# A change to a kernel

A Trainium2 kernel in raw Bass. Each change is traced through the code before it is run; then its result is given, and at the end why.

## The inputs

From the reference program:

~~~python
D_MODEL = 1024
BATCH = 1
SEQ = 256
DEPTH = 2
PLE_DIM = 256
D_FF = 2816
EPS = 1e-6
Q_BLOCK = 128
MLA_HEADS = 8
MLA_Q_LORA = 384
MLA_KV_LORA = 256
MLA_NOPE = 64
MLA_ROPE = 32
MLA_V = 64
MLA_QK = MLA_NOPE + MLA_ROPE
ROPE_THETA = 10000.0
GDN_HEADS = 4
GDN_DK = 128
GDN_DV = 128
GDN_CONV = 4
GDN_CHUNK = 64
GDN_KW = GDN_HEADS * GDN_DK
GDN_VW = GDN_HEADS * GDN_DV
GDN_CONV_CH = 2 * GDN_KW + GDN_VW
DSA_HEADS = 8
DSA_KV_HEADS = 2
DSA_HEAD_DIM = 128
IDX_HEADS = 8
IDX_DIM = 64
DSA_TOPK = 256
EVEN_IN = MLA_Q_LORA + MLA_KV_LORA + MLA_ROPE + GDN_CONV_CH + GDN_VW + 2 * GDN_HEADS
EVEN_OUT = MLA_HEADS * MLA_V + GDN_VW
ODD_IN = DSA_HEADS * DSA_HEAD_DIM + 2 * DSA_KV_HEADS * DSA_HEAD_DIM + IDX_HEADS * IDX_DIM + IDX_DIM + IDX_HEADS
ODD_OUT = DSA_HEADS * DSA_HEAD_DIM
DEPTH_2 = 1
CHUNK = 64
D_A = D_MODEL
CONV_A = 3
D_B = D_MODEL
LRU_HEADS = 16
LRU_BW = D_B // LRU_HEADS
CONV_B = 4
LRU_C = 8.0
D_C = D_MODEL
RWKV_HEAD = 64
RWKV_HEADS = D_C // RWKV_HEAD
def setup_inputs(seed=0):
    out = dict(first_inputs(seed))
    for name, value in second_inputs(seed + 1).items():
        if name != "x":
            out[name + "_2"] = value
    return out
def setup_inputs(seed=0):
    import zlib
    import numpy as np
    out = dict(_drawn_inputs(seed))
    spreads = {}
    factors = {'ln_ffn1': 2.765,
     'mla_q_a_norm': 7.411,
     'mla_kv_a_norm': 5.783,
     'mla_q_norm': 6.294,
     'mla_k_norm': 6.507,
     'gdn_out_norm': 3.519,
     'dsa_q_norm': 24.041,
     'dsa_k_norm': 23.803,
     'dsa_kidx_norm': 10.585,
     'ln_ffn2': 3.251,
     'ln_ple': 25.818,
     'merge_b_2': 63.698,
     'lru_conv_b_2': 200.0,
     'lru_ba_2': 200.0,
     'lru_bi_2': 200.0,
     'rwkv_w2_2': 46.566,
     'rwkv_a0_2': 6.18,
     'rwkv_a2_2': 6.927,
     'rwkv_kk_2': 157.205,
     'rwkv_ka_2': 14.56,
     'rwkv_lnx_g_2': 32.749,
     'rwkv_lnx_b_2': 200.0,
     'lru_wa_2': 64.0,
     'lru_wi_2': 26.028,
     'lru_a_param_2': 46.992,
     'norm2_g_2': 6.411,
     'lru_conv_w_2': 4.408}
    for name, (base, spread) in spreads.items():
        noise = np.random.default_rng([zlib.crc32(name.encode()), seed]).standard_normal(out[name].shape)
        drawn = base * np.exp(spread * noise) if base else spread * noise
        out[name] = jnp.asarray(drawn.astype(out[name].dtype))
    for name, factor in factors.items():
        out[name] = (out[name] * factor).astype(out[name].dtype)
    return out
~~~

## The kernel

This version passes the check below. Parts that the changes do not touch are left out, as marked.

~~~python
import numpy as np
import concourse.bass as bass
from concourse import mybir
from contextlib import ExitStack
T, P, D = 256, 128, 1024
KT = D // P
NB = T // P
UNIT = 8 * P
RING = 3
TURN = 6
D_FF, D_FF2 = 2816, 4096
FJ, FJ2 = D_FF // P, D_FF2 // P
# ... lines 13 to 19 left out
LOG_DECAY = -float(np.exp(np.float32(-0.5)))
# ... lines 21 to 47 left out
        at, _ = off[name]
# ... lines 49 to 76 left out
    put("reset64", np.tile(np.arange(T) % RC != 0, (P, 1)))
# ... lines 78 to 118 left out
    for name, src in (("lru_cb", "lru_conv_b_2"), ("lru_ba", "lru_ba_2"), ("lru_bi", "lru_bi_2"),
                      ("lru_a", "lru_a_param_2"), ("mu", "rwkv_mu_2"), ("w0", "rwkv_w0_2"),
                      ("a0", "rwkv_a0_2"), ("kk", "rwkv_kk_2"), ("ka", "rwkv_ka_2"), ("rk", "rwkv_rk_2"),
                      ("lnx_g", "rwkv_lnx_g_2"), ("lnx_b", "rwkv_lnx_b_2")):
# ... lines 123 to 216 left out
    def step(self, name):
        assert self.names[self.n] == name, (name, self.names[self.n])
        self.n += 1
        return 1
    def after(self, name):
        return self.names.index(name) + 1
def build(nc, a_x, a_p, a_w, a_par, a_con, out, stages=STAGES):
    f32 = mybir.dt.float32
    ALU, ACT, AX = mybir.AluOpType, mybir.ActivationFunctionType, mybir.AxisListType
    MUL, ADD, SUB, MAXOP, MINOP = ALU.mult, ALU.add, ALU.subtract, ALU.max, ALU.min
# ... lines 227 to 233 left out
    with ctx:
# ... lines 235 to 251 left out
        arena = sb("arena", [P, ARENA])
# ... lines 253 to 266 left out
        def C(name):
            at, n = con_off[name]
            return con[:, at:at + n]
# ... lines 270 to 278 left out
        def sel(n, r0=0, r1=16, m=P):
# ... lines 280 to 282 left out
        s_hi, s_lo, s_prod = sem("hi_ready"), sem("lo_ready"), sem("products_done")
# ... lines 284 to 287 left out
        s_vc = sem("vector_chain")
# ... lines 289 to 302 left out
        V, A, TE = nc.vector, nc.scalar, nc.tensor
        class Links:
            n = 0
            def step(self):
                self.n += 1
                return 1
        vc = Links()
# ... lines 310 to 312 left out
        def nth(u, i=None):
            return u + 1 if i is None else i * TURN + (u + 1)
        split_next = {"act": 0, "dve": 0}
        def act_split(act, last, i=None):
            for u in range(split_next["act"], min(last + 1, total_units)):
                act.wait_ge(arrived[u % RING], loads(u, i))
                if u >= RING:
                    act.wait_ge(s_prod, nth(u - RING, i))
                A.activation(w_hi[:, u % RING, :], raw[:, u % RING, :], ACT.Copy).then_inc(s_hi, 1)
                split_next["act"] = u + 1
        def dve_split(dve, last, i=None):
            for u in range(split_next["dve"], min(last + 1, total_units)):
                dve.wait_ge(s_hi, nth(u, i))
# ... lines 326 to 328 left out
        def cut(ap_hi, ap_lo, src):
            V.tensor_copy(ap_hi, src).then_inc(s_vc, vc.step())
# ... lines 331 to 341 left out
        def linear(pe, u, o, i=None, norm=None):
            hi, lo = h_hi, h_lo
            pe.wait_ge(s_lo, nth(u, i))
# ... lines 345 to 348 left out
            last.then_inc(s_prod, 1)
# ... lines 350 to 352 left out
        def norm_act(act, n):
# ... lines 354 to 361 left out
            A.activation(rstd[:, :], ps[:, 7, 0:T], ACT.Sqrt, bias=eps_col, scale=1.0 / D).then_inc(s_sd, 1)
            if n == len(stages):
                return
            for p_ in range(4):
                act.wait_ge(s_nrm, 4 * n + p_ + 1)
                A.activation(h_hi[:, pair_of(p_), :], whole[:, pair_of(p_), :], ACT.Copy).then_inc(s_hr, 1)
# ... lines 368 to 374 left out
        def norm_dve(dve, n, name):
# ... lines 376 to 380 left out
            def rest(p_):
                dve.wait_ge(s_hr, 4 * n + p_ + 1)
                V.tensor_tensor(h_lo[:, pair_of(p_), :], whole[:, pair_of(p_), :],
                                f(h_hi[:, pair_of(p_), :]), SUB).then_inc(s_h, 1)
# ... lines 385 to 420 left out
        def ffn_pe(pe, f_):
            def down(j, i):
                pe.wait_ge(s_act, count(f_, j, i))
                u = f_.down(j)
                pe.wait_ge(s_lo, nth(u, i))
# ... lines 426 to 429 left out
                last.then_inc(s_prod, 1)
# ... lines 431 to 440 left out
        def ffn_act(act, f_):
            def body(j, i):
                if f_.gated:
                    act_split(act, f_.ahead(j) - 2, i)
                act.wait_ge(s_prod, nth(f_.up(j) + f_.per - 2, i))
# ... lines 446 to 451 left out
        def ffn_dve(dve, f_):
            def body(j, i):
# ... lines 454 to 456 left out
                if j >= f_.bufs:
                    dve.wait_ge(s_prod, nth(f_.down(j - f_.bufs), i))
# ... lines 459 to 463 left out
                V.tensor_tensor(a_lo[:, j % f_.bufs, :], o, f(a_hi[:, j % f_.bufs, :]), SUB).then_inc(s_act, 1)
                dve_split(dve, f_.ahead(j), i)
            turns(dve, f_, "dve", body)
            dve.wait_ge(s_prod, nth(f_.down(f_.n - 1)))
            for b in range(4):
                V.scalar_tensor_tensor(x[:, pair_of(b), :], ps[:, b, :].rearrange("p (a t) -> p a t", a=2),
                                       0.5 if f_.gated else 1.0, x[:, pair_of(b), :], MUL, ADD).then_inc(s_x, 1)
# ... lines 471 to 474 left out
        def ple_in_pe(pe, s):
# ... lines 476 to 478 left out
            for g in range(2):
                u = unit_base[s] + g
                pe.wait_ge(s_lo, nth(u))
# ... lines 482 to 485 left out
                last.then_inc(s_prod, 1)
# ... lines 487 to 492 left out
        def ple_act(act, s):
            base = 8 * n_ple[s]
            for m in range(KT):
                u = unit_base[s] + 2 + m
                act_split(act, u + 2)
                act.wait_ge(s_prod, nth(u))
# ... lines 499 to 521 left out
        def out_dve(dve, s, u0):
            for m in range(KT):
                dve_split(dve, u0 + m + 2)
                dve.wait_ge(s_prod, nth(u0 + m))
                V.tensor_tensor(x[:, m, :], x[:, m, :], ps[:, 4 + m % 3, 0:T], ADD)\
                    .then_inc(s_x if m % 2 else s_add, 1)
        class Att:
# ... lines 529 to 532 left out
            def scores(self, qb):
                nk = (qb + 1) * P
# ... lines 535 to 541 left out
        def att_pe(pe, a, pe_s, act_s, dve_s):
            for qb in range(2):
                per = 4 // (qb + 1)
                nk = (qb + 1) * P
# ... lines 546 to 566 left out
        def att_act(act, a, pe_s, act_s, dve_s):
            for qb in range(2):
# ... lines 569 to 574 left out
                for b in range(2 * qb + 2):
                    act.wait_ge(pe_s.sem, pe_s.after(f"t{qb}_{b}"))
                    A.activation(a.PT[:, 4 * b:4 * b + 4, :],
                                            ps[:, 4 + b, :].rearrange("p (a b) -> p a b", a=4), ACT.Copy).then_inc(act_s.sem, act_s.step(f"pt{qb}_{b}"))
        def att_dve(dve, a, pe_s, act_s, dve_s):
            for qb in range(2):
                per, nk = 4 // (qb + 1), (qb + 1) * P
# ... lines 582 to 597 left out
                V.tensor_tensor(S, S, each(a.sm, nk), MUL).then_inc(dve_s.sem, dve_s.step(f"prob{qb}"))
                dve.wait_ge(pe_s.sem, pe_s.after(f"o{qb}_0"))
                a.evac(qb).then_inc(dve_s.sem, dve_s.step(f"out{qb}"))
        def even_mixer():
# ... lines 602 to 632 left out
            act_names = (["low", "misc", "z0", "z1", "z2", "z3", "qkv", "sq1", "sd1", "q0", "q1", "q2", "q3", "k", "sq2", "sd2"]
# ... lines 634 to 645 left out
            def evac(qb):
                o, src = (slice(0, P), slice(0, 4), slice(qb * P, qb * P + P)), \
# ... lines 648 to 670 left out
            def pe_prog(pe):
# ... lines 672 to 690 left out
                for hd in range(8):
                    for k in range(3):
                        t = hd * 3 + k
                        if t % 8 == 0:
                            pe.wait_ge(s_lo, nth(u0 + 22 + t // 8))
# ... lines 696 to 698 left out
                        if t % 8 == 7:
                            last.then_inc(s_prod, 1)
                pe.wait_ge(vector_done, vector.after("l2"))
                pe.wait_ge(s_lo, nth(u0 + 25))
# ... lines 703 to 706 left out
                last.then_inc(s_prod, 1)
                pe.wait_ge(s_lo, nth(u0 + 26))
# ... lines 709 to 714 left out
                last.then_inc(s_prod, 1)
# ... lines 716 to 720 left out
                for p_ in range(8):
# ... lines 722 to 727 left out
                    src = (qT if p_ < 4 else kT)[0:96, p_ % 4 * 2:p_ % 4 * 2 + 2, :]
                    mm(ps[0:96, 3 + p_ % 2, :], C("rot")[0:96, :], src).then_inc(tensor_done, tensor.step(f"rot{p_}"))
                pe.wait_ge(vector_done, vector.after("rope7"))
                att_pe(pe, att, tensor, scalar, vector)
                pe.wait_ge(vector_done, vector.after("gc"))
# ... lines 733 to 736 left out
                last.then_inc(tensor_done, tensor.step("gb"))
# ... lines 738 to 773 left out
                for c in range(NB):
# ... lines 775 to 779 left out
                    pe.wait_ge(vector_done, vector.after("r0" if c == 0 else "r1b"))
# ... lines 781 to 803 left out
            def act_prog(act):
                for n in range(5):
                    act_split(act, u0 + n + 2)
                    act.wait_ge(s_prod, nth(u0 + n))
# ... lines 808 to 811 left out
                act.wait_ge(s_prod, nth(u0 + 5))
                A.activation(misc, ps[:, 5, 0:T], ACT.Copy).then_inc(scalar_done, scalar.step("misc"))
                for n in range(18, 22):
                    act_split(act, u0 + n + 2)
                    act.wait_ge(s_prod, nth(u0 + n))
# ... lines 817 to 823 left out
                A.activation(rr[0:16, :], ps[0:16, 0, 0:T], ACT.Sqrt, bias=rms[0:16, 1:2],
                                      scale=rms[0:16, 0:1]).then_inc(scalar_done, scalar.step("sd1"))
                for p_ in range(4):
                    n = 22 + (6 * p_ + 5) // 8
                    act_split(act, u0 + n + 2)
                    act.wait_ge(s_prod, nth(u0 + n))
# ... lines 830 to 833 left out
                act.wait_ge(s_prod, nth(u0 + 25))
# ... lines 835 to 839 left out
                act.wait_ge(s_prod, nth(u0 + 26))
# ... lines 841 to 847 left out
                A.activation(rr[0:16, :], ps[0:16, 0, 0:T], ACT.Sqrt, bias=rms[0:16, 3:4],
                                      scale=rms[0:16, 2:3]).then_inc(scalar_done, scalar.step("sd2"))
# ... lines 850 to 853 left out
                A.activation(tiny[0:4, 0, :], tiny[0:4, 0, :], ACT.Exp, scale=-1.0).then_inc(scalar_done, scalar.step("gexp"))
# ... lines 855 to 857 left out
                act.wait_ge(tensor_done, tensor.after("gb"))
# ... lines 859 to 861 left out
                for c in range(NB):
                    act.wait_ge(vector_done, vector.after(f"dd{c}"))
                    A.activation(Dm[:, c, :, :], Dm[:, c, :, :], ACT.Exp).then_inc(scalar_done, scalar.step(f"dm{c}"))
                A.activation(dl, dl, ACT.Exp).then_inc(scalar_done, scalar.step("edl"))
                act.wait_ge(scalar_done, scalar.after("edl"))
                for c in range(NB):
                    act.wait_ge(tensor_done, tensor.after(f"tr{2 * c}"))
                    for g in range(4):
                        last = A.activation(ktok[:, c, g, :], ps[:, 4 + 2 * c, g * P:g * P + P], ACT.Copy,
                                            scale=dl[:, c, g:g + 1])
# ... lines 872 to 875 left out
                A.activation(rr[0:4, :], ps[0:4, 2, 0:T], ACT.Sqrt, bias=rms[0:4, 5:6],
                                      scale=rms[0:4, 4:5]).then_inc(scalar_done, scalar.step("sd3"))
                out_act(act, u0 + 27)
            tiny = sq[:, 12:16, :]
            def dve_prog(dve):
                for n in range(12):
                    dve_split(dve, u0 + 8 + n)
                    dve.wait_ge(s_prod, nth(u0 + 6 + n))
                    src, dst = ps[:, 5 + (n + 1) % 3, 0:T], qkv[:, n, :]
                    V.tensor_scalar(dst, src, G("gconv", 36 + n), None, MUL).then_inc(s_vc, vc.step())
# ... lines 886 to 912 left out
                for p_ in range(8):
# ... lines 914 to 919 left out
                    V.tensor_tensor(buf, buf, over(C("cos")[0:96, :], 2), MUL).then_inc(s_vc, vc.step())
                    V.wait_ge(s_vc, vc.n)
                    V.tensor_tensor(buf, buf, tmp[0:96, :, :], ADD).then_inc(vector_done, vector.step(f"rope{p_}"))
                att_dve(dve, att, tensor, scalar, vector)
                dve.wait_ge(scalar_done, scalar.after("gln"))
                V.tensor_scalar(tiny[0:4, 2, :], misc[0:4, :], G("dt_bias", 0, 4), 0.0, ADD, MAXOP).then_inc(s_vc, vc.step())
                V.wait_ge(s_vc, vc.n)
                V.tensor_tensor(tiny[0:4, 2, :], tiny[0:4, 2, :], tiny[0:4, 1, :], ADD).then_inc(s_vc, vc.step())
# ... lines 928 to 932 left out
                last.then_inc(vector_done, vector.step("gc"))
                dve.wait_ge(tensor_done, tensor.after("gb"))
# ... lines 935 to 943 left out
                for c in range(NB):
                    for g in range(4):
                        last = V.tensor_scalar(Dm[:, c, g, :], gcB[:, g, blk(c)], gcol[:, c, g:g + 1], 0.0, SUB, MINOP)
                    V.tensor_tensor(dl[:, c, :], gcB[:, :, c * P + P - 1], gcol[:, c, :], SUB).then_inc(vector_done, vector.step(f"dd{c}"))
# ... lines 948 to 975 left out
                for l in range(LV):
# ... lines 977 to 981 left out
                    for c in range(NB):
# ... lines 983 to 985 left out
                        V.tensor_tensor(fl(TT), fl(TT), ps[:, 4 + c, :], SUB).then_inc(vector_done, vector.step(f"tc{l}_{c}"))
                flat = lambda ap: ap.rearrange("p a b -> p (a b)")
                V.tensor_copy(rhs, vtok[:, 0, :, :]).then_inc(vector_done, vector.step("r0"))
                dve.wait_ge(tensor_done, tensor.after("vn0"))
                V.tensor_copy(flat(vn), ps[:, 7, :]).then_inc(vector_done, vector.step("v0"))
# ... lines 991 to 995 left out
                V.tensor_tensor(flat(rhs), vtok[:, 1, :, :].rearrange("p a b -> p (a b)"), ps[:, 6, :], SUB).then_inc(vector_done, vector.step("r1b"))
# ... lines 997 to 1013 left out
        def odd_mixer():
# ... lines 1015 to 1052 left out
            def pe_prog(pe):
# ... lines 1054 to 1057 left out
                for g, ks in enumerate(((0, 1, 2), (3, 4, 5), (6, 7))):
                    u = u0 + 15 + g
                    pe.wait_ge(s_lo, nth(u))
# ... lines 1061 to 1065 left out
                    last.then_inc(s_prod, 1)
# ... lines 1067 to 1087 left out
            def act_prog(act):
                for n in range(15):
                    act_split(act, u0 + n + 2)
                    act.wait_ge(s_prod, nth(u0 + n))
                    src = ps[:, 4 + n % 3, 0:T]
                    if n < 11:
                        A.activation(qk[:, n, :], src, ACT.Copy)
                        A.activation(sq[:, n, :], src, ACT.Square).then_inc(scalar_done, scalar.step(f"in{n}"))
                    else:
                        A.activation(qi[:, n - 11, :], src, ACT.Copy).then_inc(scalar_done, scalar.step(f"in{n}"))
                act_split(act, u0 + 20)
                act.wait_ge(tensor_done, tensor.after("n1"))
                A.activation(rr[0:16, :], ps[0:16, 2, 0:T], ACT.Sqrt, bias=rms[0:16, 5:6],
                                      scale=rms[0:16, 4:5]).then_inc(scalar_done, scalar.step("sd1"))
# ... lines 1102 to 1108 left out
            def dve_prog(dve):
                dve_split(dve, u0 + 20)
                dve.wait_ge(s_prod, nth(u0 + 17))
# ... lines 1112 to 1123 left out
                for i, (qb, hd) in enumerate(every):
# ... lines 1125 to 1128 left out
                    V.scalar_tensor_tensor(sc[:, qb, 0:n], rl[:, i % 4, 0:n], vt[:, qb, 256 + hd:257 + hd],
                                                    sc[:, qb, 0:n] if hd else keys(qb), MUL, ADD).then_inc(vector_done, vector.step(f"sc{i}"))
                dve.wait_ge(vector_done, vector.after("sc15"))
                for qb in range(NB):
                    n = (qb + 1) * P
                    w = wk[:, qb, 0:n]
                    for j in range(TOPK // 8):
                        src = sc[:, qb, 0:n] if j == 0 else w
                        V.max(m8, src).then_inc(s_vc, vc.step())
                        V.wait_ge(s_vc, vc.n)
                        V.match_replace(w, m8, src, TAKEN).then_inc(s_vc, vc.step())
# ... lines 1140 to 1142 left out
                    last = V.scalar_tensor_tensor(w, w, NEG, keys(qb), ADD, ADD)
# ... lines 1144 to 1148 left out
        def second_mixer():
# ... lines 1150 to 1152 left out
            BT, KP, VT = cv(KT, T), cv(KT, T), cv(KT, T)
# ... lines 1154 to 1156 left out
            lx = cv(2, T)
            col = cv(11, 8)
            omm = cv(26)
# ... lines 1160 to 1164 left out
            AB, AK = cv(RH, 2, P), cv(RH, 2, P)
            Ti, TT, Y = cv(RH, P), cv(RH, P), cv(RH, P)
            X = x.rearrange("p a b -> p (a b)").rearrange("p (a b) -> p a b", b=P)
            RHS, SA = Ti.rearrange("p a b -> p (a b)")[:, 0:1024], Ti.rearrange("p a b -> p (a b)")[:, 1024:2048]
            rr = lx[:, 0, :]
            LV = 6
            lv_groups = [(l, g) for l in range(LV) for g in range(4)]
            def lv_order(l):
                return [("Y", 0), ("Y", 1), ("U", 0), ("Y", 2), ("U", 1), ("Y", 3), ("U", 2), ("U", 3)]
            tensor_done, scalar_done, vector_done = sems_of("second")
            stored = nc.dram_tensor("stored", (2, P, KT, T), f32).ap()
            s_x_out, s_x_in, s_m_out, s_m_in = sem("x_stored"), sem("x_back"), sem("m_stored"), sem("m_back")
# ... lines 1177 to 1183 stand in the diff
                pe_names += [f"{k}{b}_{0}_{g}" for g in range(4) for k in "Y"]
                pe_names += [f"{k}{b}_{l}_{g}" for l in range(1, LV) for k, g in lv_order(l)]
                act_names += [f"tk{b}_{j}" for j in range(3)]
                act_names += [f"yc{b}_{l}_{g}" for l in range(1, LV) for g in range(4)]
                dve_names += [f"am{b}_{g}" for g in range(4)] + [f"x{b}"]
                dve_names += [f"tc{b}_{l}_{g}" for l in range(LV) for g in range(4)] + [f"z{b}"]
                for c in (2 * b, 2 * b + 1):
                    pe_names += [f"rhs{c}", f"sa{c}", f"y{c}"] + ([f"st{c}"] if c < 3 else [])
                    act_names += [f"sac{c}"]
                    dve_names += [f"rh{c}", f"yo{c}"] + ([f"s{c}"] if c < 3 else [])
            pe_names += ["mean", "var", "bc"]
            act_names += ["sqy", "sd"]
            dve_names += ["cen", "rs", "m"]
            tensor = Steps(tensor_done, pe_names)
            scalar = Steps(scalar_done, act_names)
            vector = Steps(vector_done, dve_names)
            small = 7
            def nth_unit(t, n):
                return u0 + 2 + 12 * t + n
            def unit(t, i):
                return u0 + 2 + 12 * t + (i if i < 7 else i - 4)
            reader = {0: ("a", "ca"), 1: ("v", "xa"), 2: ("v", "ba"), 3: ("a", "ga"), 4: ("v", "u"), 5: ("a", "gb"),
                      6: ("a", "gtb"), 7: ("a", "lg"), 8: ("a", "lg"), 9: ("a", "wd"), 10: ("a", "wd"),
                      11: ("a", "wd"), 12: ("v", "r"), 13: ("v", "k"), 14: ("v", "v"), 15: ("a", "gc"),
                      16: ("a", "nk"), 17: ("v", "bo")}
            def bank(i):
                return ps[:, i % 6, 0:T]
# ... lines 1211 to 1218 left out
            def pe_prog(pe):
                for n in range(2):
                    linear(pe, u0 + n, bank(n), norm=None if n else order["second"])
                pe.wait_ge(vector_done, vector.after("lx"))
                pe.wait_ge(vector_done, vector.after("lxc"))
                for t in range(KT):
                    for i in range(7):
                        bank_free(pe, t, i)
                        linear(pe, unit(t, i), bank(i))
                    u = u0 + 2 + 12 * t + small
                    pe.wait_ge(s_lo, nth(u))
                    pe.wait_ge(vector_done, vector.after(f"{t}_u"))
                    for i in (7, 8):
                        bank_free(pe, t, i)
                        last = wmm(bank(i), u, i - 7, a_hi[:, 0, :], a_lo[:, 0, :])
                    last.then_inc(tensor_done, tensor.step(f"{t}_lru"))
                    for i in (9, 10, 11):
                        bank_free(pe, t, i)
                        last = wmm(bank(i), u, i - 7, a_hi[:, (1, 1, 2)[i - 9], :], a_lo[:, (1, 1, 2)[i - 9], :])
                    last.then_inc(s_prod, 1)
                    for i in range(12, 16):
                        bank_free(pe, t, i)
                        linear(pe, unit(t, i), bank(i))
                    bank_free(pe, t, 16)
                    pe.wait_ge(vector_done, vector.after(f"{t}_k2"))
                    mm(bank(16), pairs, dv(t, "k2")).then_inc(tensor_done, tensor.step(f"{t}_kk"))
                    bank_free(pe, t, 17)
                    pe.wait_ge(vector_done, vector.after(f"{t}_bp"))
                    mm(bank(17), pairs, dv(t, "bp")).then_inc(tensor_done, tensor.step(f"{t}_bonus"))
                for b in range(NB):
# ... lines 1249 to 1302 left out
                    for c in (2 * b, 2 * b + 1):
# ... lines 1304 to 1319 left out
                        last.then_inc(tensor_done, tensor.step(f"sa{c}"))
# ... lines 1321 to 1329 left out
                        if c < 3:
# ... lines 1331 to 1335 left out
                            last.then_inc(tensor_done, tensor.step(f"st{c}"))
                pe.wait_ge(vector_done, vector.after("yo3"))
                for t in range(KT):
                    last = mm(ps[:, t // 2, t % 2 * T:t % 2 * T + T], pairs, VT[:, t, :])
                last.then_inc(tensor_done, tensor.step("mean"))
                pe.wait_ge(scalar_done, scalar.after("sqy"))
                for t in range(KT):
                    last = mm(ps[0:16, 4, 0:T], C("onehot2")[:, 14 - 2 * t:30 - 2 * t], BT[:, t, :], t == 0, t == KT - 1)
# ... lines 1344 to 1352 left out
            names = ("ca ga gb gtb sa si sw aa g2 ea th p1 p2 p3 mu nk gc "
                     "cx ya u t1 lw cum cl r k kr k2 bp tmp").split()
            def dv(t, name):
                return bufs[t % 2][names.index(name)]
            def act_prog(act):
                lo, _ = par_off["lru_a"]
                A.activation(col[:, 0, :], par[:, lo:lo + 8], ACT.Abs).then_inc(scalar_done, scalar.step("spa"))
                act.wait_ge(scalar_done, scalar.after("spa"))
                A.activation(col[:, 1, :], col[:, 0, :], ACT.Exp, scale=-1.0).then_inc(scalar_done, scalar.step("spe"))
                act.wait_ge(vector_done, vector.after("sp1"))
                A.activation(col[:, 3, :], col[:, 2, :], ACT.Ln).then_inc(scalar_done, scalar.step("spl"))
                act.wait_ge(vector_done, vector.after("lx"))
                act_split(act, nth_unit(0, 2))
                A.activation(lx[0:64, 0, :], lx[0:64, 0, :], ACT.Tanh)
                A.activation(lx[:, 1, :], lx[:, 1, :], ACT.Sigmoid).then_inc(scalar_done, scalar.step("lora"))
                for t in range(KT):
                    d = lambda n: dv(t, n)
                    st = lambda ins, n: ins.then_inc(scalar_done, scalar.step(f"{t}_{n}"))
                    if t >= 2:
                        act.wait_ge(vector_done, vector.after(f"{t - 2}_bo"))
                    act_split(act, nth_unit(t, 2))
                    act.wait_ge(s_prod, nth(unit(t, 0)))
                    st(A.activation(d("ca"), bank(0), ACT.Copy), "ca")
                    act_split(act, nth_unit(t, 5))
                    act.wait_ge(s_prod, nth(unit(t, 3)))
                    st(A.activation(d("ga"), bank(3), ACT.Sigmoid, bias=G("merge_b", t)), "ga")
                    act_split(act, nth_unit(t, 7))
                    act.wait_ge(s_prod, nth(unit(t, 5)))
                    st(A.activation(d("gb"), bank(5), ACT.Gelu_apprx_tanh), "gb")
                    act_split(act, nth_unit(t, 8))
                    act.wait_ge(s_prod, nth(unit(t, 6)))
                    st(A.activation(d("gtb"), bank(6), ACT.Sigmoid, bias=G("merge_b", 8 + t)), "gtb")
                    act_split(act, nth_unit(t, 9))
                    act.wait_ge(tensor_done, tensor.after(f"{t}_lru"))
                    A.activation(d("sa"), bank(7), ACT.Sigmoid, bias=G("lru_ba", t))
                    st(A.activation(d("si"), bank(8), ACT.Sigmoid, bias=G("lru_bi", t)), "lg")
                    act.wait_ge(s_prod, nth(nth_unit(t, small)))
                    A.activation(d("sw"), bank(9), ACT.Sigmoid, bias=G("w0", t))
                    A.activation(d("aa"), bank(10), ACT.Sigmoid, bias=G("a0", t))
                    st(A.activation(d("g2"), bank(11), ACT.Copy), "wd")
                    act_split(act, nth_unit(t, 10))
                    act.wait_ge(scalar_done, scalar.after(f"{t}_lg"))
# ... lines 1395 to 1405 stand in the diff
                    act_split(act, nth_unit(t, 14))
                    act.wait_ge(vector_done, vector.after(f"{t}_t1"))
                    st(A.activation(d("mu"), d("t1"), ACT.Sqrt), "mult")
                    act.wait_ge(tensor_done, tensor.after(f"{t}_kk"))
                    st(A.activation(d("nk"), bank(16), ACT.Sqrt), "nk")
                for b in range(NB):
                    for j in range(3):
                        act.wait_ge(tensor_done, tensor.after(f"tok{b}_{j}"))
                        if j == 0 and b == 0:
                            act.wait_ge(vector_done, vector.after("7_bo"))
                        for k in range(2):
                            last = A.activation(tok[:, j, k * 512:(k + 1) * 512], ps[:, 2 * j + k, :], ACT.Copy)
                        last.then_inc(scalar_done, scalar.step(f"tk{b}_{j}"))
                    for l in range(1, LV):
                        for g in range(4):
# ... lines 1421 to 1423 left out
                            A.activation(Y[:, 4 * g:4 * g + 4, :],
                                                  ps[:, g % 2, :].rearrange("p (a b) -> p a b", a=4), ACT.Copy).then_inc(scalar_done, scalar.step(f"yc{b}_{l}_{g}"))
                    for c in (2 * b, 2 * b + 1):
                        r = slice(64 * (c % 2), 64 * (c % 2) + 64)
                        act.wait_ge(tensor_done, tensor.after(f"sa{c}"))
                        for k in range(2):
                            last = A.activation(SA[r, 512 * k:512 * k + 512], ps[r, 2 + k, :], ACT.Copy)
                        last.then_inc(scalar_done, scalar.step(f"sac{c}"))
                act.wait_ge(vector_done, vector.after("cen"))
                A.activation(BT, VT, ACT.Square).then_inc(scalar_done, scalar.step("sqy"))
                act.wait_ge(tensor_done, tensor.after("var"))
                rms = C("rms")
                A.activation(rr[0:16, :], ps[0:16, 4, 0:T], ACT.Sqrt, bias=rms[0:16, 7:8],
# ... lines 1437 to 1444 stand in the diff
                V.tensor_scalar(omm, par[:, lo:lo + n_], -1.0, 1.0, MUL, ADD).then_inc(vector_done, vector.step("omm"))
                dve.wait_ge(scalar_done, scalar.after("spe"))
                e_, w_ = col[:, 1, :], col[:, 2, :]
                V.tensor_scalar(w_, e_, 1.0, None, ADD).then_inc(vector_done, vector.step("sp1"))
                dve.wait_ge(vector_done, vector.after("sp1"))
                V.tensor_scalar(col[:, 4, :], w_, -1.0, None, ADD).then_inc(s_vc, vc.step())
                V.wait_ge(s_vc, vc.n)
                V.tensor_scalar(col[:, 5, :], col[:, 4, :], 0.0, None, ALU.is_equal).then_inc(s_vc, vc.step())
                V.wait_ge(s_vc, vc.n)
                V.tensor_tensor(col[:, 4, :], col[:, 4, :], col[:, 5, :], ADD).then_inc(s_vc, vc.step())
                V.wait_ge(s_vc, vc.n)
                V.reciprocal(col[:, 4, :], col[:, 4, :]).then_inc(s_vc, vc.step())
                V.wait_ge(s_vc, vc.n)
                dve.wait_ge(scalar_done, scalar.after("spl"))
                V.tensor_tensor(col[:, 4, :], col[:, 4, :], col[:, 3, :], MUL).then_inc(s_vc, vc.step())
                V.wait_ge(s_vc, vc.n)
                V.tensor_tensor(col[:, 4, :], col[:, 4, :], col[:, 5, :], ADD).then_inc(s_vc, vc.step())
                V.wait_ge(s_vc, vc.n)
                V.tensor_tensor(col[:, 4, :], col[:, 4, :], e_, MUL).then_inc(s_vc, vc.step())
                V.wait_ge(s_vc, vc.n)
                la, _ = par_off["lru_a"]
# ... lines 1466 to 1474 stand in the diff
                dve.wait_ge(scalar_done, scalar.after("lora"))
                cut(a_hi[:, 1:3, :], a_lo[:, 1:3, :], lx).then_inc(vector_done, vector.step("lxc"))
                for t in range(KT):
                    d = lambda n: dv(t, n)
                    st = lambda ins, n: ins.then_inc(vector_done, vector.step(f"{t}_{n}"))
                    now = lambda n: dve.wait_ge(vector_done, vector.after(f"{t}_{n}"))
                    aw = lambda n: dve.wait_ge(scalar_done, scalar.after(f"{t}_{n}"))
                    aw("ca")
                    dve_split(dve, nth_unit(t, 3))
                    dve.wait_ge(s_prod, nth(unit(t, 1)))
                    st(V.tensor_tensor(d("cx"), d("ca"), bank(1), MUL), "xa")
                    now("xa")
                    V.tensor_scalar(d("ya"), d("cx"), G("conv_a", 16 + t), None, MUL).then_inc(s_vc, vc.step())
                    V.wait_ge(s_vc, vc.n)
                    for q in (1, 2):
                        V.scalar_tensor_tensor(d("ya")[:, q:T], d("cx")[:, 0:T - q], G("conv_a", 8 * (2 - q) + t),
                                                     d("ya")[:, q:T], MUL, ADD).then_inc(s_vc, vc.step())
                        V.wait_ge(s_vc, vc.n)
                    dve_split(dve, nth_unit(t, 4))
                    dve.wait_ge(s_prod, nth(unit(t, 2)))
                    st(V.tensor_tensor(d("ya"), d("ya"), bank(2), MUL), "ba")
                    dve_split(dve, nth_unit(t, 6))
                    dve.wait_ge(s_prod, nth(unit(t, 4)))
                    V.tensor_scalar(d("u"), bank(4), G("lru_conv", 24 + t), G("lru_cb", t), MUL, ADD).then_inc(s_vc, vc.step())
                    V.wait_ge(s_vc, vc.n)
                    for q in (1, 2, 3):
                        last = V.scalar_tensor_tensor(d("u")[:, q:T], bank(4)[:, 0:T - q],
                                                      G("lru_conv", 8 * (3 - q) + t), d("u")[:, q:T], MUL, ADD)
                        if q < 3:
                            last.then_inc(s_vc, vc.step())
                            V.wait_ge(s_vc, vc.n)
                    last.then_inc(s_vc, vc.step())
                    if t:
                        dve.wait_ge(s_prod, nth(nth_unit(t - 1, small)))
                    V.wait_ge(s_vc, vc.n)
                    st(cut(a_hi[:, 0, :], a_lo[:, 0, :], d("u")), "u")
                    dve_split(dve, nth_unit(t, 8))
                    aw("ga")
                    V.tensor_tensor(M[:, t, :], d("ya"), d("ga"), MUL)
                    aw("gtb")
                    V.tensor_tensor(d("gb"), d("gb"), d("gtb"), MUL)
                    dve_split(dve, nth_unit(t, 9))
# ... lines 1517 to 1539 stand in the diff
                    st(V.tensor_tensor(d("k2"), d("kr"), d("kr"), MUL), "k2")
                    V.tensor_scalar(d("tmp"), d("aa"), -1.0, G("ka", t), ADD, MUL).then_inc(s_vc, vc.step())
                    V.wait_ge(s_vc, vc.n)
                    V.scalar_tensor_tensor(d("k"), d("tmp"), 1.0, d("k"), ADD, MUL).then_inc(s_vc, vc.step())
                    V.wait_ge(s_vc, vc.n)
                    st(V.scalar_tensor_tensor(d("bp"), d("r"), G("rk", t), d("k"), MUL, MUL), "bp")
                    aw("dec")
                    V.tensor_tensor(AR[:, t, 1, :], d("r"), d("p1"), MUL)
                    V.tensor_tensor(KP[:, t, :], d("k"), d("p2"), MUL)
                    V.tensor_copy(EC[:, t, :], d("p1")[:, RC - 1:T:RC])
                    dve_split(dve, nth_unit(t, 14))
                    aw("mult")
                    V.memset(d("mu")[:, 0:1], 1.0).then_inc(s_vc, vc.step())
                    V.wait_ge(s_vc, vc.n)
                    V.tensor_tensor(d("si"), d("si"), d("mu"), MUL).then_inc(s_vc, vc.step())
                    V.wait_ge(s_vc, vc.n)
                    V.tensor_tensor_scan(d("th"), d("ea"), d("si"), 0.0, MUL, ADD).then_inc(s_vc, vc.step())
                    V.wait_ge(s_vc, vc.n)
                    V.tensor_tensor(d("th"), d("th"), d("gb"), MUL).then_inc(s_vc, vc.step())
                    V.wait_ge(s_vc, vc.n)
                    V.tensor_tensor(M[:, t, :], M[:, t, :], d("th"), ADD).then_inc(s_vc, vc.step())
                    V.wait_ge(s_vc, vc.n)
                    aw("nk")
                    V.tensor_scalar(d("nk"), d("nk"), 1e-12, None, MAXOP).then_inc(s_vc, vc.step())
                    V.wait_ge(s_vc, vc.n)
                    V.reciprocal(d("nk"), d("nk")).then_inc(s_vc, vc.step())
                    V.wait_ge(s_vc, vc.n)
                    V.tensor_tensor(d("kr"), d("kr"), d("nk"), MUL).then_inc(s_vc, vc.step())
                    V.wait_ge(s_vc, vc.n)
                    V.tensor_tensor(AR[:, t, 0, :], d("kr"), d("p3"), MUL)
                    V.tensor_tensor(d("kr"), d("kr"), d("aa"), MUL).then_inc(s_vc, vc.step())
                    V.wait_ge(s_vc, vc.n)
                    V.tensor_tensor(BT[:, t, :], d("kr"), d("p2"), MUL)
                    V.tensor_tensor(GC[:, t, :], d("g2"), d("gc"), MUL).then_inc(s_vc, vc.step())
                    V.wait_ge(s_vc, vc.n)
                    dve.wait_ge(tensor_done, tensor.after(f"{t}_bonus"))
                    V.tensor_tensor(d("tmp"), bank(17), VT[:, t, :], MUL).then_inc(s_vc, vc.step())
                    V.wait_ge(s_vc, vc.n)
                    V.scalar_tensor_tensor(d("tmp"), d("tmp"), G("lnx_b", t), GC[:, t, :], ADD, MUL).then_inc(s_vc, vc.step())
                    V.wait_ge(s_vc, vc.n)
                    st(V.tensor_tensor(M[:, t, :], M[:, t, :], d("tmp"), ADD), "bo")
                mask2 = con[:, con_off["strict64"][0]:con_off["strict64"][0] + 2 * P]
                for b in range(NB):
                    v4 = lambda ap: ap.rearrange("p (t h) a b -> p t h (a b)", h=2)
                    for g in range(4):
                        dve.wait_ge(tensor_done, tensor.after(f"A{b}_{g}"))
                        o = 4 * (g % 2)
                        for hf in range(2):
                            for q, dst in ((0, AB), (2, AK)):
                                last = V.tensor_tensor(v4(dst)[:, 2 * g:2 * g + 2, hf, :],
# ... lines 1590 to 1597 left out
                    for g in range(4):
# ... lines 1599 to 1601 left out
                        V.tensor_tensor(TT[:, s4, :], over(ident, 4), X[:, s4, :], SUB).then_inc(s_vc, vc.step())
                        V.wait_ge(s_vc, vc.n)
                        V.tensor_tensor(X[:, s4, :], AB[:, s4, 0, :], over(levels[:, 1, :], 4), MUL).then_inc(vector_done, vector.step(f"tc{b}_0_{g}"))
                    for l in range(1, LV):
                        for g in range(4):
# ... lines 1607 to 1612 left out
                            V.tensor_tensor(TT[:, s4, :], TT[:, s4, :],
                                                     ps[:, 4 + g % 2, :].rearrange("p (a b) -> p a b", a=4), SUB).then_inc(vector_done, vector.step(f"tc{b}_{l}_{g}"))
# ... lines 1615 to 1617 left out
                    for c in (2 * b, 2 * b + 1):
# ... lines 1619 to 1626 left out
                        V.tensor_copy(VT[:, :, toks(c)], ps[:, 4, :].rearrange("p (a b) -> p a b", a=8)).then_inc(vector_done, vector.step(f"yo{c}"))
                        if c < 3:
                            dve.wait_ge(tensor_done, tensor.after(f"st{c}"))
# ... lines 1630 to 1654 left out
                V.tensor_tensor(VT, VT, GC, MUL).then_inc(s_vc, vc.step())
                V.wait_ge(s_vc, vc.n)
                dve.wait_ge(s_m_in, 16)
                V.tensor_tensor(M, M, VT, ADD).then_inc(s_vc, vc.step())
# ... lines 1659 to 1686 left out
        def _(sp):
# ... lines 1688 to 1690 left out
            for dst, src in ((x[:, :, :], a_x), (con[:, :], a_con), (par[:, :], a_par)):
                sp.dma_start(dst, src).then_inc(s_const, 16)
# ... lines 1693 to 1699 left out
            for s in range(rest):
                u = rounds * RING + s
                sp.wait_ge(s_lo, nth(u - RING))
# ... lines 1703 to 1774 left out
~~~

## The check

Each version is built for the chip and then run in the instruction-level simulator with its race detector on. The run must end, and the outputs must be finite and agree with the reference within bounds. A version can fail by a data race, a semaphore race, a deadlock, NaN or inf, wrong values, a read of memory that it has not written, or a refusal by the build. The simulator fills memory that was never written with NaN and refuses most reads of bytes that still belong to an earlier tile.

## Change 1, to the kernel above

~~~diff
--- before.py
+++ after.py
@@ -1177,7 +1177,7 @@
             pe_names, act_names, dve_names = [], ["spa", "spe", "spl", "lora"], ["omm", "sp1", "sp", "lx", "lxc"]
             for t in range(KT):
                 pe_names += [f"{t}_lru", f"{t}_kk", f"{t}_bonus"]
-                act_names += [f"{t}_{n}" for n in ("ca", "ga", "gb", "gtb", "lg", "wd", "ea", "dec", "gc", "mult", "nk")]
+                act_names += [f"{t}_{n}" for n in ("ca", "ga", "gb", "gtb", "lg", "wd", "ea", "r0", "dec", "k0", "v0", "gc", "mult", "nk")]
                 dve_names += [f"{t}_{n}" for n in ("xa", "ba", "u", "t1", "cum", "r", "k", "v", "k2", "bp", "bo")]
             for b in range(NB):
                 pe_names += [f"tok{b}_{j}" for j in range(3)] + [f"A{b}_{g}" for g in range(4)]
@@ -1395,11 +1395,20 @@
                     if t == 0:
                         act.wait_ge(vector_done, vector.after("sp"))
                     A.activation(d("ea"), d("sa"), ACT.Exp, scale=col[:, 8, t:t + 1])
+                    A.activation(d("t1"), d("sa"), ACT.Exp, scale=col[:, 10, t:t + 1])
                     st(A.activation(d("th"), d("sa"), ACT.Tanh, scale=col[:, 9, t:t + 1]), "ea")
+                    act.wait_ge(s_prod, nth(unit(t, 12)))
+                    st(A.activation(d("r"), bank(12), ACT.Copy, scale=omm[:, t:t + 1]), "r0")
                     act.wait_ge(vector_done, vector.after(f"{t}_cum"))
-                    A.activation(d("p1"), d("cum"), ACT.Exp)
-                    A.activation(d("p2"), d("cum"), ACT.Exp, scale=-1.0)
-                    st(A.activation(d("p3"), d("cl"), ACT.Exp), "dec")
+                    A.activation(d("p1"), d("cum"), ACT.Exp, scale=LOG_DECAY)
+                    A.activation(d("p2"), d("cum"), ACT.Exp, scale=-LOG_DECAY)
+                    st(A.activation(d("p3"), d("cl"), ACT.Exp, scale=LOG_DECAY), "dec")
+                    act_split(act, nth_unit(t, 11))
+                    act.wait_ge(s_prod, nth(unit(t, 13)))
+                    st(A.activation(d("k"), bank(13), ACT.Copy, scale=omm[:, 8 + t:9 + t]), "k0")
+                    act_split(act, nth_unit(t, 12))
+                    act.wait_ge(s_prod, nth(unit(t, 14)))
+                    st(A.activation(VT[:, t, :], bank(14), ACT.Copy, scale=omm[:, 16 + t:17 + t]), "v0")
                     act_split(act, nth_unit(t, 13))
                     act.wait_ge(s_prod, nth(unit(t, 15)))
                     st(A.activation(d("gc"), bank(15), ACT.Sigmoid, bias=G("merge_b", 16 + t)), "gc")
@@ -1437,8 +1446,6 @@
                                       scale=rms[0:16, 6:7]).then_inc(scalar_done, scalar.step("sd"))
                 out_act(act, u0 + 98)
             def shifted(dst, src, n, name=None):
-                V.tensor_scalar(dst, src, omm[:, n:n + 1], None, MUL).then_inc(s_vc, vc.step())
-                V.wait_ge(s_vc, vc.n)
                 return V.scalar_tensor_tensor(dst[:, 1:T], src[:, 0:T - 1], G("mu", n), dst[:, 1:T], MUL, ADD)
             def dve_prog(dve):
                 lo, n_ = par_off["mu"]
@@ -1466,9 +1473,12 @@
                 V.scalar_tensor_tensor(col[:, 6, :], par[:, la:la + 8], 0.0, col[:, 4, :], MAXOP, ADD).then_inc(s_vc, vc.step())
                 V.wait_ge(s_vc, vc.n)
                 V.tensor_scalar(col[:, 8, :], col[:, 6, :], -8.0, None, MUL)
+                V.tensor_scalar(col[:, 10, :], col[:, 6, :], -16.0, None, MUL)
                 V.tensor_scalar(col[:, 9, :], col[:, 6, :], 8.0, None, MUL).then_inc(vector_done, vector.step("sp"))
                 for n in range(2):
                     dve.wait_ge(s_prod, nth(u0 + n))
+                    V.tensor_scalar(lx[:, n, :], bank(n), omm[:, 24 + n:25 + n], None, MUL).then_inc(s_vc, vc.step())
+                    V.wait_ge(s_vc, vc.n)
                     last = shifted(lx[:, n, :], bank(n), 24 + n)
                 last.then_inc(vector_done, vector.step("lx"))
                 dve_split(dve, nth_unit(0, 2))
@@ -1517,23 +1527,19 @@
                     aw("lg")
                     V.tensor_tensor(d("si"), d("si"), d("u"), MUL)
                     aw("ea")
-                    V.tensor_tensor(d("t1"), d("ea"), d("ea"), MUL).then_inc(s_vc, vc.step())
-                    V.wait_ge(s_vc, vc.n)
                     st(V.scalar_tensor_tensor(d("t1"), d("t1"), 1.0, d("th"), ADD, MUL), "t1")
                     aw("wd")
-                    V.tensor_scalar(d("lw"), d("sw"), LOG_DECAY, None, MUL).then_inc(s_vc, vc.step())
-                    V.wait_ge(s_vc, vc.n)
-                    V.tensor_tensor_scan(d("cum"), C("reset64"), d("lw"), 0.0, MUL, ADD).then_inc(s_vc, vc.step())
-                    V.wait_ge(s_vc, vc.n)
-                    st(V.tensor_tensor(d("cl"), d("cum"), d("lw"), SUB), "cum")
+                    V.tensor_tensor_scan(d("cum"), C("reset64"), d("sw"), 0.0, MUL, ADD).then_inc(s_vc, vc.step())
+                    V.wait_ge(s_vc, vc.n)
+                    st(V.tensor_tensor(d("cl"), d("cum"), d("sw"), SUB), "cum")
                     dve_split(dve, nth_unit(t, 10))
-                    dve.wait_ge(s_prod, nth(unit(t, 12)))
+                    aw("r0")
                     st(shifted(d("r"), bank(12), t), "r")
                     dve_split(dve, nth_unit(t, 11))
-                    dve.wait_ge(s_prod, nth(unit(t, 13)))
+                    aw("k0")
                     st(shifted(d("k"), bank(13), 8 + t), "k")
                     dve_split(dve, nth_unit(t, 12))
-                    dve.wait_ge(s_prod, nth(unit(t, 14)))
+                    aw("v0")
                     st(shifted(VT[:, t, :], bank(14), 16 + t), "v")
                     V.tensor_scalar(d("kr"), d("k"), G("kk", t), None, MUL).then_inc(s_vc, vc.step())
                     V.wait_ge(s_vc, vc.n)
~~~

### Trace

1. The hunks in order.
- Name lists: `act_names` gains `r0` after `ea`, and `k0`, `v0` after `dec`.
- ACT loop: new Exp into `t1` (scale `col[:, 10]`). New Copies of banks 12, 13 and 14 into `r`, `k` and `VT[:, t]`, scaled by `omm`. `LOG_DECAY` moves into the three decay Exps, and `act_split` calls are added for units 11 and 12.
- `shifted`: loses its `tensor_scalar` and the `s_vc` wait behind it.
- DVE setup: `col[:, 10]` is written, and the `lx` loop gets the `tensor_scalar` and wait back explicitly.
- DVE loop: the `ea*ea` product and the `lw` scaling go, each with its wait. The `s_prod` waits before r, k and v become `aw("r0")`, `aw("k0")` and `aw("v0")`.

2. Name order. ACT traces `ea`, `r0`, `dec`, `k0`, `v0`, `gc`, `mult`, `nk`, which matches the list, so the `step` assertion holds. The DVE list is unchanged and its program still gives t1, cum, r, k, v, k2, bp, bo.

3. Bounds and first writes. `col = cv(11, 8)` has slots 0 to 10, so slot 10 is legal. It is written before the slot 9 instruction that increments `sp`, and ACT waits for `sp` at t=0 before the Exp. `omm = cv(26)` is read at t, 8+t and 16+t, at most 23. Its step `omm` precedes `sp`, so the same wait covers ACT. A per-partition pointer scale on a PSUM-source Copy is legal: the Trainium skill lets ACTIVATE take scale as a [128,1] pointer, and `ktok` uses that form.

4. Arithmetic. `ea = exp(-8 s a)`, so `exp(-16 s a)` equals `ea` squared. `(t1+1)*th` is still 1 minus that square. The scan is linear, so scanning `sw` and scaling by `LOG_DECAY` inside Exp gives the old p1, p2 and p3; `cl = cum - sw` agrees. The split of `shifted` keeps its columns: t, 8+t, 16+t, and 24+n for `lx`. No printed line still reads `lw`. Values close.

5. Can ACT overwrite a buffer still in use? `t1`, `r` and `k` live in `bufs[t % 2]`. For t=2, ACT waits for `0_bo`, the last DVE step of t=0, which follows every DVE reader of those buffers. For t=0 and 1 ACT has passed `sp` and product waits. `VT[:, t, :]` has a separate slice per t. Closed by `act.wait_ge(vector_done, vector.after(f"{t - 2}_bo"))`.

6. PSUM. Banks for i=12, 13, 14, 15 are 0, 1, 2, 3. ACT reads bank 0 after `s_prod` of unit 8, and DVE reads it after `r0`, so the two reads of one bank do not overlap. Likewise `k0` and `v0`. The `reader` table still names DVE steps r, k and v for 12 to 14; each comes after the ACT copy of that bank, so freeing on it also covers ACT. Closed.

7. Deadlock at a middle trip, using local unit numbers. ACT waits for unit 8 (i=12) before `cum`. PE needs `s_lo` for unit 8, and DVE split through unit 9 before `aw("lg")`. Bank 0's former reader `gtb` is done. DVE reaches `cum` without needing `r0`. After `r`, `dve_split(11)` needs `s_hi` of 11, which ACT issues after `dec`; that split needs product 8, already seen. `k0` needs product 9, whose split is done. `act_split(12)` also needs product 9. `v0` needs product 10, which DVE splits before `aw("r0")`. Unit 11 is split after `r`, so `gc` can proceed. At t=7 unit 12 is the first output unit, u0+98, and `act_split` caps at `total_units`. No cycle.

8. Removed waits on DVE itself, one at a time. The removed `ea*ea` wait: `t1` now comes from ACT and `aw("ea")` covers it, as `th` follows it in ACT's FIFO. The removed `lw` wait: the scan reads `sw`, covered by `aw("wd")`. The scan-to-`cl` wait stays.

The waits inside `shifted` did two things. They ordered the scaled copy before the shifted add, now done by `r0`, `k0` and `v0`. They also held DVE until every earlier DVE instruction had finished. Does anything after `shifted(d("k"), ...)` depend on that second effect?

9. After the change the DVE stream is:
- `st(shifted(d("k"), bank(13), 8 + t), "k")`, writing `k[:, 1:T]`;
- `dve_split(dve, nth_unit(t, 12))`, then `aw("v0")`;
- `st(shifted(VT[:, t, :], bank(14), 16 + t), "v")`;
- `V.tensor_scalar(d("kr"), d("k"), G("kk", t), None, MUL)`, reading all of `k`.

Before the change, v's `tensor_scalar` incremented `s_vc` and DVE waited on it. That instruction stood behind k's add, so its completion put k's add before the `kr` read. Now no `now("k")` and no `s_vc` wait stands between them.

10. Does another wait order it indirectly? `v0` follows product 10, whose `bank_free(14)` concerns bank 2's earlier reader `lg`; PE reaches i=14 without waiting for `k`. ACT reaches `v0` through `dec`, `k0` and `act_split(12)`, which depend on `cum` and products 8 to 10, not on vector step `k`. The printed `s_hi` wait in `dve_split` likewise comes from ACT. Three lines of `dve_split` are left out, and the printed part shows no wait on DVE's own completion. The Trainium skill, on VectorE, says that the pipeline flush does not make a same-engine read-after-write safe and asks for a semaphore. It also measures that one intervening instruction hides the stale read on the chip, yet that is a timing effect, not an ordering, and a race detector looks for the ordering.

11. Neighbouring reads. `r` is read in `bp`, after `s_vc` waits behind `kr`, which lie behind the `r` add on the same in-order engine; closed. `VT` is read near `bo`, also after such waits; closed. The later `k` update follows those waits too. In the `lx` loop the n=0 add is covered by n=1's explicit `s_vc` wait and by `lx`. Only the `kr` read loses its cover, and it does so in every t from 0 to 7.

12. Weighing. Names, bounds, banks, progress and arithmetic hold. The removed `s_vc` wait in the v shift was also the only printed ordering between DVE's write of `d("k")` and its read for `d("kr")`. The access pair is unordered on every schedule and is first met at t=0. The forecast is a data race, with the remaining doubt on how the detector treats two same-engine instructions with others between them.

Verdict before the run: it fails with a data race (chance of passing: 13 in 100).

### Result

The version failed with a data race.

~~~text
RaceCondition: Single-core race (core 0)
READ(arena) without proper synchronization with prior op WRITE(arena) which is DVE instruction #1154, but this READ is only synchronized with DVE instructions through #1151.
Prior Instruction I-11959 : DVE TensorScalarPtr wait:S[second_scalar_steps]>=14 out=[dt.float32@arena_set+20371:[[31736, 128], [1, 255]]] in=[dt.float32@ps_set+512:[[4096, 128], [1, 255]], dt.float32@par_set+269:[[343, 128], [1, 1]], dt.float32@arena_set+20371:[[31736, 128], [1, 255]]] op0=AluOpType.mult reverse0=False op1=AluOpType.add reverse1=False apply_transpose=False is_tensor_scalar_addr=False is_scalar_tensor_tensor=True is_tensor_tensor_scan=False negate_second_output=False  update:S[second_vector_steps]++1
Current Instruction I-11964 : DVE TensorScalarPtr out=[dt.float32@arena_set+20626:[[31736, 128], [1, 256]]] in=[dt.float32@arena_set+20370:[[31736, 128], [1, 256]], dt.float32@par_set+303:[[343, 128], [1, 1]]] op0=AluOpType.mult reverse0=False op1=AluOpType.bypass reverse1=False apply_transpose=False is_tensor_scalar_addr=False is_scalar_tensor_tensor=False is_tensor_tensor_scan=False negate_second_output=False  update:S[vector_chain]++1
~~~

## Trying a fix

Step 9 found it: #1154 is the t=0 `k` add (255 columns at arena 20371, after `k0` at 14), and the current instruction is the `kr` read of 256 columns from 20370, synchronized only through #1151. A `now("k")` before the v add restores the order.

~~~diff
--- before.py
+++ after.py
@@ -1541,4 +1541,5 @@
                     dve_split(dve, nth_unit(t, 12))
                     aw("v0")
+                    now("k")
                     st(shifted(VT[:, t, :], bank(14), 16 + t), "v")
                     V.tensor_scalar(d("kr"), d("k"), G("kk", t), None, MUL).then_inc(s_vc, vc.step())
~~~

The wait puts the `k` add, and the `r` add before it, ahead of the `kr` read. Placed before the v add, it leaves no uncounted increment in flight, and `k` depends on nothing later, so no deadlock arises. The `s_vc` wait after `kr` covers `VT`. The remaining risk is the `r` increment, no longer held behind `cum` by a wait; `dd0` and `dd1` follow the same pattern in the passing kernel. Chance of passing: 88 in 100.

The patched version passed the check.

The run confirms that `now("k")` cures the fault: the `kr` read now waits for k's completion. It also holds the v add behind the k add, as the `s_vc` wait in `shifted` did before, and the whole change stays. The forecast's risk over `r` after `cum` did not come true. The printed code shows no other place to mend; the patched version was not run on a chip.

## Why change 1 failed

The deciding rule comes from the message: a VectorE read of what VectorE wrote needs a wait or an explicit drain that puts that write's completion first; the wait may be on the write itself, on a later VectorE compute instruction, or on something that another engine issued after it had itself waited for either. Before the change, v's scaling stood behind k's add, and its `s_vc` wait covered both. The Trainium skill on VectorE agrees that the DRAIN gives no such safety, but measures that one intervening DVE op removes the stale read. Here v's add intervenes, so on trn2 likely only the checker objects.

The trace in hindsight. The forecast was right. Step 9 decided it, and step 8 had already named the lost second effect of the wait in `shifted`.

Steps 6 and 10 leaned on `bank_free`, whose definition is not printed, and steps 7 and 10 on `dve_split`, three of whose lines are left out. The message settles that doubt for the pair: nothing in the left-out lines gave the missing ordering. It also settles step 12's doubt, since the checker objects despite instructions in between. The patched version passed, which supports the closures on names, banks and progress in steps 2, 6 and 7. No second fault showed.

To carry over. When a chain wait on VectorE is removed, as when its work moves to another engine, check which earlier VectorE writes that wait also covered, and whether a later VectorE read of them still stands behind a wait that implies their completion, directly or through another engine.
